# A change to a kernel

A Trainium2 kernel in raw Bass. Each change is traced through the code before it is run; then its result is given, and at the end why.

## The inputs

From the reference program:

~~~python
D_MODEL = 1024
BATCH = 1
SEQ = 1024
DEPTH = 1
D_MIX = D_MODEL
M_HEADS = 4
M_DH = 96
M_W = M_HEADS * M_DH
M_CHUNK = 64
M_CONV = 4
A_HEADS = 6
A_KV = 2
A_DH = 64
A_W = A_HEADS * A_DH
A_KVW = A_KV * A_DH
WINDOW = 128
S_HEADS = 4
S_DH = 64
S_W = S_HEADS * S_DH
S_BLOCK = 128
EPS = 1e-6
SPLITS = (M_W, M_W, M_HEADS, M_HEADS, M_W,
          A_W, A_KVW, A_KVW, A_W,
          S_W, S_W, S_W, S_W)
N_IN = int(sum(SPLITS))
OFFSETS = tuple(int(o) for o in np.cumsum(SPLITS)[:-1])
DEPTH_2 = 2
N_EVEN = (DEPTH_2 + 1) // 2
N_ODD = DEPTH_2 // 2
NSA_HEADS = 8
HEAD_DIM = 64
KV_GROUPS = 2
HEADS_PER_GROUP = NSA_HEADS // KV_GROUPS
N_BRANCH = 3
CMP_BLOCK = 32
CMP_STRIDE = 16
CMP_HIDDEN = 128
SEL_BLOCK = 64
SEL_TOPK = 8
WINDOW_2 = 512
Q_BLOCK = 128
FORCE_BONUS = 1e4
NEG = -1e30
POOL_WIDTH = D_MODEL // 2
POOL_WINDOWS = (2, 4, 8, 16)
POOL_GROUPS = len(POOL_WINDOWS)
POOL_GROUP_DIM = POOL_WIDTH // POOL_GROUPS
NSA_WIDTH = NSA_HEADS * HEAD_DIM
CONV_WIDTH = 31
def setup_inputs(seed=0):
    out = dict(first_inputs(seed))
    for name, value in second_inputs(seed + 1).items():
        if name != "x":
            out[name + "_2"] = value
    return out
def setup_inputs(seed=0):
    import zlib
    import numpy as np
    out = dict(_drawn_inputs(seed))
    spreads = {}
    factors = {'g_post': 2.948,
     'm_conv_b': 6.396,
     'm_b_i': 64.0,
     'm_norm_g': 4.623,
     'm_skip': 7.615,
     'a_sinks': 43.937,
     'cmp_pos_k_2': 29.645,
     'conv_b_pw1_2': 6.078,
     'conv_b_dw_2': 3.332,
     'conv_ln_b_2': 6.388,
     'conv_b_pw2_2': 3.951,
     'cmp_pos_v_2': 3.131}
    for name, (base, spread) in spreads.items():
        noise = np.random.default_rng([zlib.crc32(name.encode()), seed]).standard_normal(out[name].shape)
        drawn = base * np.exp(spread * noise) if base else spread * noise
        out[name] = __import__('jax').numpy.asarray(drawn.astype(out[name].dtype))
    for name, factor in factors.items():
        out[name] = (out[name] * factor).astype(out[name].dtype)
    return out
~~~

## The kernel

This version passes the check below. Parts that the changes do not touch are left out, as marked.

~~~python
import concourse.bass as bass
from concourse import mybir
from contextlib import ExitStack
F32 = mybir.dt.float32
F32R = mybir.dt.float32r
ALU = mybir.AluOpType
ACT = mybir.ActivationFunctionType
AX = mybir.AxisListType
P = 128
S = 1024
D = 1024
KC = D // P
TB = S // P
EPS = 1e-6
LN_EPS = 1e-5
NEG = -1e30
BIGF = 3e38
M_H, M_D, M_CONV = 4, 96, 4
M_W = M_H * M_D
A_H, A_D, A_W, A_KVW = 6, 64, 384, 128
S_H, S_D, S_W = 4, 64, 256
C_MU, C_MVG, C_MZ = 0, M_W, 2 * M_W + 2 * M_H
C_AQ = C_MZ + M_W
C_AK = C_AQ + A_W
C_AZ = C_AK + 2 * A_KVW
C_SQ = C_AZ + A_W
C_SK, C_SV, C_SZ = C_SQ + S_W, C_SQ + 2 * S_W, C_SQ + 3 * S_W
VGW = M_W + 2 * M_H
N_H, N_G, N_D = 8, 2, 64
N_CMP = 63
FF = 2816
FC = FF // P
CONV_W = 31
HALF = (1024 + CONV_W - 1) // 2
N_EVEN, N_ODD = 16, 15
GC = 256
G_N = FF // GC
G_T = 3 * G_N
SLOT = KC * VGW
(V_C, V_BMOD, V_GPRE, V_GPOST, V_MIX, V_FFN, V_BPW1, V_BDW, V_LNG, V_LNB, V_BPW2) = (
    0, 8, 32, 40, 48, 64, 80, 96, 104, 112, 120)
V_WDW, V_FINAL = 128, 376
V_CW, V_CB, V_NG, V_SKIP, V_PS = 384, 400, 404, 408, 412
V_POS = 416
N_COLS = 448
# ... lines 46 to 49 left out
def build(nc, x, c, w_mod, b_mod, g_pre, g_post, w_in, m_conv_w, m_conv_b, m_wq, m_wk, m_b_i, m_b_f,
# ... lines 51 to 55 left out
    with ExitStack() as ctx:
        base = (nc.sbuf_base + 31) // 32 * 32
        ARENA = 212480
        ctx.enter_context(nc.sbuf_tensor("arena", [P, ARENA // 4], F32))
        def place(name, shape, offset, dtype=F32):
            size = 4
            for n in shape[1:]:
                size *= n
            assert offset + size <= ARENA, name
            return nc.alloc_sbuf_tensor_at(name, shape, dtype, offset=base + offset)
        def sem(name):
            return ctx.enter_context(nc.semaphore(name))
        A_RING = 4 * KC * S
        A_SC = A_RING + 4 * 2 * SLOT
        A_SMALL = A_SC + 4 * 4 * S
        A_MAIN = A_SMALL + 4352
        A_BIG = A_MAIN + 4 * KC * S
        A_DISTS = A_BIG + 4 * FC * S
        xt = place("xt", [P, KC, S], 0)
        qt = place("qt", [P, N_H, S], 0, F32R)
        ring = place("ring", [P, 2, SLOT], A_RING)
        sc = place("sc", [P, 4, S], A_SC)
        cols = place("cols", [P, N_COLS], A_SMALL)
        ident = place("ident", [P, P], A_SMALL + 1792)
        ones = place("ones", [P, P], A_SMALL + 2304)
        stat = place("stat", [P, 16, 4], A_SMALL + 2816)
        misc = place("misc", [P, 288], A_SMALL + 3072)
        ht = place("ht", [P, KC, S], A_MAIN)
# ... lines 84 to 93 left out
        PASSES = ((0, 0), (1, 0), (0, 1))
# ... lines 95 to 97 left out
        ps = ctx.enter_context(nc.psum_tensor("ps", [P, 4096], F32))
        def bank(b, n=1):
            return ps[:, 512 * b:512 * (b + n)]
        def part(a, shape=None, parts=P):
            n = 1
            for s_ in shape:
                n *= s_
            v = big[0:parts, a:a + n]
            if len(shape) == 2:
                return v.rearrange("p (a b) -> p a b", a=shape[0])
            if len(shape) == 3:
                return v.rearrange("p (a b c) -> p a b c", a=shape[0], b=shape[1])
            return v
# ... lines 111 to 146 left out
        hid = part(21024, (2, N_CMP + 1))
        hbias = part(21152, (2,))
        cdist = part(21156, (TB, N_CMP))
        force = part(21664, (TB, 16))
        imp = part(21792, (16 * 6,))
        psum_p = part(21888, (2, 68))
        pw_rc = part(22024, (16,))
        den = part(22040, (4, 4))
        flat_ht = ht[:, :, :].rearrange("p a b -> p (a b)")
        crow = flat_ht[:, 2112:2624].rearrange("p (g n) -> p g n", g=2)
        oacc = flat_ht[:, 2624:3648].rearrange("p (i n) -> p i n", i=2)
        pt = sc[:, 2:4, :].rearrange("p a b -> p (a b)")
        w2k, w2v = misc[:, 64:192], misc[:, 192:256]
        zp = part(0, (KC, 2, HALF))
        zc = part(8432, (KC, S))
        tap_tiles = sc[:, 0:2, :].rearrange("p a b -> p (a b)")[:, 0:2 * CONV_W * 32].rearrange(
            "p (c t n) -> p c t n", c=2, t=CONV_W)
        stacked = sc[:, 2, 0:32]
        quarter_sums = [part(17648 + 512 * i, (512,)) for i in range(7)] + [sc[:, 2, 512:1024]]
        sg = part(16624, (S,))
        later = part(21616, (HALF - 1,))
        sum_taps = part(22144, (N_EVEN, KC))
        s = Signals()
        s.w_used = sem("w_used")
        s.par_in = sem("par_in")
        s.x_in = sem("x_in")
        s.small_in = sem("small_in")
        s.const_ok = sem("const_ok")
        s.stage_end = sem("stage_end")
        s.tr_done = sem("tr_done")
        s.tr_free = sem("tr_free")
        s.cols_ok = sem("cols_ok")
        s.c_act = sem("c_act")
        s.mod_done = sem("mod_done")
        s.sq_ready = sem("sq_ready")
        s.sq_used = sem("sq_used")
        s.rs_ready = sem("rs_ready")
        s.sum_done = sem("sum_done")
        s.h_mul = sem("h_mul")
        s.h_hi = sem("h_hi")
        s.h_ok = sem("h_ok")
        s.x_add = sem("x_add")
        s.w_hi = sem("w_hi")
        s.w_split = sem("w_split")
        s.act_hi = sem("act_hi")
        s.act_ready = sem("act_ready")
        s.pad_ok = sem("pad_ok")
        s.diag_ok = sem("diag_ok")
        s.conv_out = sem("conv_out")
        s.zc_ok = sem("zc_ok")
# ... lines 197 to 275 left out
        T_IN = len(tiles)
        tiles += [6, 2, 1, 1, 2, 1, 1, 1, 1]
        T_QK = len(tiles)
        tiles += [2]
        T_OUT = len(tiles)
        tiles += [2] * 4
        T_NIN = len(tiles)
        NIN_TILES = "kv_c w1 q q w1 k v u u".split()
        tiles += [{"kv_c": 1, "w1": 1, "q": 4, "k": 2, "v": 2, "u": 1}[kind] for kind in NIN_TILES]
        T_POOL = len(tiles)
        tiles += [1]
        T_MIX = len(tiles)
        tiles += [1] * 4
        T_F = []
# ... lines 290 to 296 left out
        def freed(t):
            split_before = sum(max(0, min(G_T, t - 1 - t0)) for t0 in T_F)
            if any(t0 <= t - 2 < t0 + G_T for t0 in T_F):
                return s.w_split, split_before
            return s.w_used, t - 1 - split_before
        def slot(t, parts=P):
            return ring[0:parts, t % 2, :]
        def tile_of(t, k, n):
            return slot(t)[:, 0:k * n].rearrange("p (k n) -> p k n", k=k)
        win_v = w_in[0].rearrange("(k p) n -> p k n", p=P)
        nin_v = nsa_w_in_2[0].rearrange("(k p) n -> p k n", p=P)
        STAGES = ("loaded attention_in attended mlstm_in mlstm_rows mlstm_qk mlstm_scanned mlstm_out "
                  "y_1 x_1 mixer_in mixer_attended mixer_turned x_2 x_3 convolved conv_normed x_4 x_5").split()
        def stage(eng, name):
            eng.drain().then_inc(s.stage_end, 1)
            eng.wait_ge(s.stage_end, 4 * (STAGES.index(name) + 1))
        J_IN = 0
        J_IN2 = J_IN + 3 + 3 + 3 + 2 + 4 + 2
        J_OUT = J_IN2 + 4 + 4 + 4
        J_NIN = J_OUT + 8
        J_MIX = J_NIN + 2 + 4 + 2 + 4 + 4
        J_PW2 = J_MIX + 8
        def a_slope(h):
            return 2.0 ** (-8.0 * (h + 1) / A_H)
        def n_slope(h):
            return 2.0 ** (-(h + 1))
        def unit(kind, i, h, q, k, w, v, dist=None, slope=1.0, gate=None, g=0, first=True, last=True):
            un = Unit()
            un.kind, un.i, un.h, un.q, un.k, un.w, un.v = kind, i, h, q, k, w, v
            un.dist, un.slope, un.gate, un.g = dist, slope, gate, g
            un.block = ("swa", "stick").index(kind) * TB + i if kind in ("swa", "stick") else 2 * TB + i
            un.first, un.last = first, last
            return un
        def rows_of(half):
            return slice(64 * half, 64 * half + 64)
# ... lines 332 to 381 left out
        N_NSA = len(nsa_units)
        N_SWA = len(swa_units)
        N_FIRST = N_SWA + len(stick_units)
        LAG, LAG_STICK = 2, 3
        N_PAR = 21
        N_F, N_PW = (0, FC + KC), FC
        N_A = (0, FC)
        N_DOWN = (8, 8 + 8 * G_N)
        LAST = 1 + 3 * (G_N - 1) + 1
        PE_CONV = (KC - 2, KC - 1)
        H_MUL = {0: 0, 3: 8, 5: 16, 6: 24}
        H_OK = {0: 0, 2: 8, 3: 16, 4: 24, 5: 32, 6: 40, 7: 48}
        def weights_row(n):
            return first_rows[:, n % 4, :]
        def block_end(units, i):
            return i == len(units) - 1 or units[i + 1].i != units[i].i
        x_kept = nc.dram_tensor("x_kept", [P, KC, S], F32)[:, :, :]
        block = ctx.enter_context(nc.Block())
        @block.sync
        def _(sp):
            def load(dst, src, arrived):
                sp.dma_start(dst, src).then_inc(arrived, 16)
            for half in range(2):
                load(big[:, 4096 * half:4096 * half + 4096].rearrange("p (t d) -> p t d", d=D),
                     x[0].rearrange("(t p) d -> p t d", p=P)[:, 4 * half:4 * half + 4, :], s.x_in)
            def rows(v, n, w=P):
                return v.rearrange("(a b) -> a b", b=w)
# ... lines 409 to 439 left out
            def tile(t, *pairs):
                if t >= 2:
                    sp.wait_ge(*freed(t))
                for dst, src in pairs:
                    load(dst, src, w_ready[t % 2])
            def joined(t, src, pieces):
                w, at, pairs = tile_of(t, KC, sum(n for _, n in pieces)), 0, []
                for c0, n in pieces:
                    pairs.append((w[:, :, at:at + n], src[:, :, c0:c0 + n]))
                    at += n
                tile(t, *pairs)
# ... lines 451 to 537 left out
        def _(pe):
            mm = pe.matmul
            def need(t):
                pe.wait_ge(w_ready[t % 2], arrives[t])
            def group(j):
                if j >= 2:
                    pe.wait_ge(g_free[j % 2], j // 2)
                return bank(2 * (j % 2), 2)
            def feature_chunk(j, w, kk, src, m, norm=None):
                o = group(j)
                for half in range(2):
                    for k in range(kk):
                        if norm is not None and half == 0:
                            pe.wait_ge(s.h_ok, H_OK[norm] + k + 1)
                        last = mm(o[0:m, 512 * half:512 * half + 512], w(k), src(k)[:, 512 * half:512 * half + 512],
                                  start=k == 0, stop=k == kk - 1)
                last.then_inc(s.g_out, 1)
            def used():
                pe.drain().then_inc(s.w_used, 1)
            pe.wait_ge(s.const_ok, 2)
            pe.wait_ge(s.par_in, 16 * N_PAR)
            for i, (n, o) in enumerate(((128, 0), (128, 128), (128, 256), (32, V_CW), (32, V_POS))):
                last = pe.transpose(ps[:, o:o + n], sc[0:n, 0, P * i:P * i + P], ident[0:n, 0:n])
            last.then_inc(s.tr_done, 1)
            pe.wait_ge(s.x_in, 32)
            for k in range(KC):
                b = 2 + 2 * (k % 2)
                if k >= 2:
                    pe.wait_ge(s.tr_free, k - 1)
                for t in range(TB):
                    last = pe.transpose(ps[:, 512 * b + P * t:512 * b + P * t + P],
                                        big[:, D * t + P * k:D * t + P * k + P], ident[:, :])
                last.then_inc(s.tr_done, 1)
            def norm_sum(n):
                pe.wait_ge(s.sq_used, 8 * n + 8)
                for half in range(2):
                    last = mm(bank(6 + half), ones[:, :], sc[:, 2, 512 * half:512 * half + 512], start=True, stop=True)
                last.then_inc(s.sum_done, 1)
            norm_sum(0)
            pe.wait_ge(s.w_used, KC)
            for n in range(24):
                last = mm(ps[:, 512 + n:513 + n], mod_sum[:, P * n:P * n + P], ones[:, 0:1], start=True, stop=True)
            last.then_inc(s.mod_done, 1)
            stage(pe, "loaded")
            hs = lambda k: ht[:, k, :]
            j = [J_IN]
            def wide(t, n, c0, m, count, norm=None):
                w = tile_of(t, KC, n)
                for i in range(count):
                    feature_chunk(j[0], lambda k: w[:, k, c0 + m * i:c0 + m * i + m], KC, hs, m,
                                  norm if i == 0 else None)
                    j[0] += 1
            def tokens(t, n, c0, m, per, stride):
                w = tile_of(t, KC, n)
                for i in range(TB // per):
                    o = group(j[0])
                    for b in range(per):
                        for k in range(KC):
                            last = mm(o[:, stride * b:stride * b + m], ht[:, k, P * (per * i + b):P * (per * i + b) + P],
                                      w[:, k, c0:c0 + m], start=k == 0, stop=k == KC - 1)
                    last.then_inc(s.g_out, 1)
                    j[0] += 1
# ... lines 600 to 606 left out
            def attention(units, n0, lag):
                N = len(units)
# ... lines 609 to 747 left out
            def compressed_tokens(kv):
                for g in range(2):
                    pe.wait_ge(s.cmp_hid, 2 * kv + g + 1)
                    if kv:
                        pe.wait_ge(s.cmp_copied, g + 1)
                    o = (3584, 3136)[g]
                    if kv == 0:
                        last = mm(ps[:, o:o + N_CMP], w2k, hid[:, g, 0:N_CMP], start=True, stop=True)
                    else:
                        last = mm(ps[0:N_CMP, o:o + 64], hid[:, g, 0:N_CMP], w2v, start=True, stop=True)
                    last.then_inc(s.cmp_h2, 1)
# ... lines 759 to 822 left out
            def n_heads(i):
                t = nsa_turn[i]
                pe.wait_ge(s.o_made, i + 1)
                pe.wait_ge(s.n_copied, t - 1)
                for c_ in range(4):
                    last = pe.transpose(ps[:, 2048 + 512 * (t % 2) + P * c_:2048 + 512 * (t % 2) + P * c_ + P],
                                        oacc[:, i % 2, P * c_:P * c_ + P], ident[:, :])
                last.then_inc(s.n_turned, 1)
# ... lines 831 to 853 left out
            def product(t0, j0, norm=None, src=hs):
                for i in range(4):
                    t = t0 + i
                    need(t)
                    w = tile_of(t, KC, 256)
                    for m in range(2):
                        feature_chunk(j0 + 2 * i + m, lambda k: w[:, k, P * m:P * m + P], KC, src, P,
                                      norm if i + m == 0 else None)
                    used()
# ... lines 863 to 880 left out
            def split_mm(o, part_, w, rows, start, stop):
                return mm(o, w, rows, start=start and part_ == 0, stop=stop and part_ == 2)
# ... lines 883 to 922 left out
            def ffn(l, norm):
                gates_and_ups(l, 0, 0, norm)
                with nc.tensor.Fori(0, (G_N - 1) // 2) as i:
                    for r in range(2):
                        gates_and_ups(l, i, 1 + r)
                        downs(l, i, r, True)
                downs(l, 0, G_N - 1, False)
# ... lines 930 to 937 left out
            def tap_sums(c_, parity):
                n = PE_CONV[c_]
                for t in range(CONV_W):
                    plane, m = (t + parity) % 2, (t + parity) // 2
                    for i in range(4):
                        rows = slice(32 * i, 32 * i + 32)
                        j_ = t % 4
                        last = mm(bank(4 * parity + i)[32 * j_:32 * j_ + 32, :], tap_tiles[rows, c_, t, :],
                                  zp[rows, n, plane, m:m + 512], start=t < 4, stop=t >= CONV_W - 4)
                last.then_inc(s.conv_out, 1)
            def fold(c_, parity):
                pe.wait_ge(s.conv_taken, 2 * c_ + parity + 1)
                for i in range(4):
                    last = mm(bank(4 * parity)[32 * i:32 * i + 32, :], stacked, quarter_sums[4 * parity + i],
                              start=True, stop=True)
                last.then_inc(s.fold_out, 1)
# ... lines 954 to 966 left out
            for k in range(KC):
                if k in PE_CONV:
                    pe.wait_ge(s.zc_ok_pe, 2 * PE_CONV.index(k) + 2)
                else:
                    pe.wait_ge(s.zc_ok, k + 1)
                for half in range(2):
                    last = mm(bank(2 + half), ones[:, :], zc[:, k, 512 * half:512 * half + 512],
                              start=k == 0, stop=k == KC - 1)
            last.then_inc(s.mean_done, 1)
            stage(pe, "convolved")
            for k in range(KC):
                pe.wait_ge(s.sq_ready, 8 * 5 + k + 1)
                for half in range(2):
                    last = mm(bank(6 + half), ones[:, :], sc[:, k % 2, 512 * half:512 * half + 512],
                              start=k == 0, stop=k == KC - 1)
                last.then_inc(s.sq_used, 1)
            stage(pe, "conv_normed")
            product(T_PW2, J_PW2, norm=5)
            norm_sum(6)
            stage(pe, "x_4")
            ffn(1, 6)
            norm_sum(7)
            stage(pe, "x_5")
            pe.wait_ge(s.h_ok, H_OK[7] + 8)
            for t in range(TB):
                if t >= 2:
                    pe.wait_ge(s.out_ready, t - 1)
                for k in range(KC):
                    last = pe.transpose(ps[:, 1024 * (t % 2) + P * k:1024 * (t % 2) + P * k + P],
                                        ht[:, k, P * t:P * t + P], ident[:, :])
                last.then_inc(s.ft_done, 1)
        @block.scalar
        def _(a):
            f = a.activation
            chained = [0]
            def chain(ins):
                chained[0] += 1
                ins.then_inc(s.act_chain, 1)
                a.wait_ge(s.act_chain, chained[0])
            a.wait_ge(s.cols_ok, 1)
            f(misc[:, 8:16], cols[:, V_C:V_C + 8], ACT.Silu).then_inc(s.c_act, 1)
            def square(n, k, src):
                if 8 * n + k >= 2:
                    a.wait_ge(s.sq_used, 8 * n + k - 1)
                f(sc[:, k % 2, :], src[:, k, :], ACT.Square).then_inc(s.sq_ready, 1)
            def root(n, eps=EPS):
                if n == 5:
                    a.wait_ge(s.sq_used, 8 * n + 8)
                else:
                    a.wait_ge(s.sum_done, n + 1 - (n > 5))
                f(sc[:, 3, :], bank(6, 2), ACT.Sqrt, bias=eps, scale=1.0 / D).then_inc(s.rs_ready, 1)
            for k in range(KC):
                a.wait_ge(s.tr_free, k + 1)
                if k == 0:
                    a.wait_ge(s.tr_done, 1)
                square(0, k, xt)
            root(0)
            stage(a, "loaded")
            for k in range(KC):
                a.wait_ge(s.h_mul, k + 1)
                f(ht[:, k, :], ht[:, k, :], ACT.Identity, bias=misc[:, 16 + k:17 + k]).then_inc(s.h_ok, 1)
            def copy_out(j, jobs):
                for outs, m, per, stride, pieces, funcs, scale in jobs:
                    a.wait_ge(s.g_out, j + 1)
                    src = bank(2 * (j % 2), 2)[0:m, :]
# ... lines 1032 to 1053 left out
            def copy_pt(n, un):
                a.wait_ge(s.pt_done, n + 1)
                if n >= 2:
                    a.wait_ge(s.pv_done, n - 1)
                e = min(P, un.w)
                blocks = (un.w + P - 1) // P
                f(sc[0:e, 2 + n % 2, 0:P * blocks], ps[0:e, 2048:2048 + P * blocks], ACT.Copy).then_inc(s.pt_copied, 1)
            def soft_attention(units, n0):
                N = len(units)
                for i in range(N + LAG):
                    if i < N:
                        un, n = units[i], n0 + i
                        a.wait_ge(s.l_done, n + 1)
                        r = stat[:, n % 16, :]
                        row = weights_row(n)[:, 0:un.w]
                        f(r[:, 3:4], misc[:, 2 + un.h:3 + un.h], ACT.Exp, bias=r[:, 0:1])
                        f(row, row, ACT.Exp, bias=r[:, 0:1], scale=-1.0, accum_out=r[:, 1:2]).then_inc(s.exp_done, 1)
                    if i >= LAG:
                        copy_pt(n0 + i - LAG, units[i - LAG])
            def stick_attention(units, n0):
                N = len(units)
# ... lines 1075 to 1104 left out
            chain(f(hr(2), hr(2), ACT.Exp, scale=-1.0))
            f(hr(2), hr(2), ACT.Ln, bias=1.0).then_inc(s.rows_b, 1)
            a.wait_ge(s.rows_c, 1)
            f(sc[32:36, 0, :], sc[32:36, 0, :], ACT.Exp)
# ... lines 1109 to 1112 left out
            for n in range(2 * M_H):
                a.wait_ge(s.qk_done, n + 1)
                dst = mq[:, n, :] if n < M_H else mkt[:, n - M_H, :]
                f(dst, ps[0:M_D, 1024 * (n % 2):1024 * (n % 2) + 1024], ACT.Copy,
                  scale=M_D ** -0.5 if n < M_H else 1.0).then_inc(s.qk_copied, 1)
            stage(a, "mlstm_qk")
            for t in range(TB):
# ... lines 1120 to 1131 left out
            a.wait_ge(s.ms_sum, 1)
            f(mst[:, 3], mst[:, 2], ACT.Sqrt, bias=EPS, scale=1.0 / M_D).then_inc(s.ms_root, 1)
            stage(a, "mlstm_out")
            for k in range(KC):
# ... lines 1136 to 1141 left out
            for k in range(KC):
                a.wait_ge(s.x_add, k + 1)
                square(2, k, xt)
            a.dma_start(x_kept, xt[:, :, :]).then_inc(s.x_spilled, 16)
            root(2)
            stage(a, "x_1")
            def queries(j, i):
                a.wait_ge(s.g_out, j + 1)
                if i == 0:
                    a.wait_ge(s.x_spilled, 16)
                src = bank(2 * (j % 2), 2)
                f(qt[0:64, i, :], src[0:64, :], ACT.Copy, scale=N_D ** -0.5 / n_slope(i)).then_inc(s.q_high, 1)
                f(qt[64:128, 4 + i, :], src[64:128, :], ACT.Copy, scale=N_D ** -0.5 / n_slope(i + 4)).then_inc(s.q_high, 1)
            def keys(j, br):
                a.wait_ge(s.g_out, j + 1)
                src = bank(2 * (j % 2), 2)
                for g in range(2):
                    for half in range(2):
                        last = f(kt[64 * half:64 * half + 64, 4 * br + g, :], src[64 * g:64 * g + 64, :], ACT.Copy)
                last.then_inc(s.k_high, 1)
            def hidden_values(kv):
                a.wait_ge(s.cmp_bias, kv + 1)
                if kv:
                    a.wait_ge(s.cmp_h2, 2)
                for g in range(2):
                    f(hid[:, g, 0:N_CMP], ps[:, 2048 + 512 * g:2048 + 512 * g + N_CMP], ACT.Gelu_apprx_tanh,
                      bias=hbias[:, kv:kv + 1]).then_inc(s.cmp_hid, 1)
            for kv, pairs in enumerate((pairs_k, pairs_v)):
                j = J_NIN + kv
# ... lines 1171 to 1189 left out
            def n_exps(un):
                a.wait_ge(s.n_biased, un.n + 1)
                r = stat[:, un.n % 16, :]
                if un.kind == "cmp":
                    for m in range(4):
                        row = crow[:, un.g, 64 * m:64 * m + N_CMP]
                        last = f(row, row, ACT.Exp, bias=r[:, m:m + 1], scale=-1.0)
                    last.then_inc(s.c_exp, 1)
                else:
                    row = ht[:, 4 + un.row % 4, 0:un.w]
                    f(row, row, ACT.Exp, bias=r[:, 0:1], scale=-1.0).then_inc(s.n_exp, 1)
            def n_copies(un):
                for m, (_, blocks) in enumerate(un.pieces):
                    t, p_ = un.turn + m, un.piece + m
                    a.wait_ge(s.n_turned, t + 1)
                    if p_ >= 4:
                        a.wait_ge(s.n_summed, p_ - 3)
                    f(pt[:, 512 * (p_ % 4):512 * (p_ % 4) + P * blocks],
                      ps[:, 2048 + 512 * (t % 2):2048 + 512 * (t % 2) + P * blocks], ACT.Copy).then_inc(s.n_copied, 1)
            for step in range(N_NSA + 6):
                if step < N_NSA:
                    n_exps(nsa_units[step])
                if step == N_NSA:
                    a.dma_start(xt[:, :, :], x_kept).then_inc(s.x_back, 16)
                if 0 <= step - 2 < N_NSA:
                    n_copies(nsa_units[step - 2])
# ... lines 1216 to 1222 left out
            for g in range(4):
                a.wait_ge(s.pool_mm, g + 1)
                f(ht[:, 4 + g, :], ps[:, 2048 + 1024 * (g % 2):3072 + 1024 * (g % 2)], ACT.Copy,
                  scale=cols[:, V_PS + g:V_PS + g + 1]).then_inc(s.pool_copied, 1)
            stage(a, "mixer_turned")
            def product_squares(n, j0):
                for k in range(KC):
                    j = j0 + k
                    a.wait_ge(g_free[j % 2], j // 2 + 1)
                    square(n, k, xt)
                root(n)
            product_squares(3, J_MIX)
            stage(a, "x_2")
            def gates(l, i, group_):
                for m in range(2):
                    n = N_F[l] + 2 * group_ + m
                    a.wait_ge(s.gate_out, i * 4 + (n + 1))
                    if group_:
                        a.wait_ge(s.act_ready, i * 4 + (N_A[l] + 2 * group_ + m - 1))
                    f(sc[:, m, :], bank(2 * m, 2), ACT.Silu).then_inc(s.gate_free, 1)
            def ffn(l, norm):
                for k in range(KC):
                    a.wait_ge(s.h_mul, H_MUL[norm] + k + 1)
                    f(h_part[0][:, k, :], sc[:, k % 2, :], ACT.Copy).then_inc(s.h_hi, 1)
                gates(l, 0, 0)
                with nc.scalar.Fori(0, (G_N - 1) // 2) as i:
                    for r in range(2):
                        gates(l, i, 1 + r)
                for k in range(KC):
                    a.wait_ge(s.down_free, N_DOWN[l] + 8 * (G_N - 1) + k + 1)
                    square(norm + 1, k, xt)
                root(norm + 1)
# ... lines 1255 to 1257 left out
            for n in range(KC):
                a.wait_ge(s.gate_out, N_PW + n + 1)
                a.wait_ge(s.up_free, N_PW + n + 1)
                f(sg, bank(0, 2), ACT.Sigmoid, bias=cols[:, V_BPW1 + 8 + n:V_BPW1 + 9 + n]).then_inc(s.gate_free, 1)
            for c_, n in enumerate(PE_CONV):
                for parity in range(2):
# ... lines 1264 to 1267 left out
                for parity in range(2):
                    a.wait_ge(s.fold_out, 2 * c_ + parity + 1)
                    f(zc[:, n, :].rearrange("p (m two) -> p two m", two=2)[:, parity, :], bank(4 * parity), ACT.Identity,
                      bias=cols[:, V_BDW + n:V_BDW + n + 1]).then_inc(s.zc_ok_pe, 1)
            a.wait_ge(s.mean_done, 1)
            f(sc[:, 2, :], bank(2, 2), ACT.Copy, scale=1.0 / D).then_inc(s.mean_copied, 1)
            stage(a, "convolved")
            for k in range(KC):
# ... lines 1276 to 1278 left out
            for k in range(KC):
                a.wait_ge(s.h_mul, H_MUL[5] + k + 1)
                f(ht[:, k, :], zc[:, k, :], ACT.Silu, bias=cols[:, V_LNB + k:V_LNB + k + 1],
                  scale=cols[:, V_LNG + k:V_LNG + k + 1]).then_inc(s.h_ok, 1)
            stage(a, "conv_normed")
            product_squares(6, J_PW2)
# ... lines 1285 to 1293 left out
        def _(v):
# ... lines 1295 to 1297 left out
            def chain(ins):
                chained[0] += 1
                ins.then_inc(s.dve_chain, 1)
                v.wait_ge(s.dve_chain, chained[0])
            def paired(ins):
                chained[0] += 1
                ins.then_inc(s.dve_chain, 1)
                v.wait_ge(s.dve_chain, chained[0] - 1)
# ... lines 1306 to 1308 left out
            def sum_square(n, k):
                v.wait_ge(s.sq_ready, 8 * n + k + 1)
                if k == 0:
                    v.tensor_copy(sc[:, 2, :], sc[:, 0, :]).then_inc(s.sq_used, 1)
                else:
                    v.wait_ge(s.sq_used, 8 * n + k)
                    tt(sc[:, 2, :], sc[:, 2, :], sc[:, k % 2, :], add).then_inc(s.sq_used, 1)
            def added_and_squared(n, put):
                for k in range(KC + 1):
                    if k < KC:
                        put(k)
                    if k >= 1:
                        sum_square(n, k - 1)
            v.wait_ge(s.tr_done, 1)
            v.tensor_copy(cols[:, :], ps[:, 0:N_COLS]).then_inc(s.cols_ok, 1)
            def turned(k):
                v.wait_ge(s.tr_done, k + 2)
                v.tensor_copy(xt[:, k, :], bank(2 + 2 * (k % 2), 2)).then_inc(s.tr_free, 1)
            added_and_squared(0, turned)
            v.wait_ge(s.cols_ok, 1)
            v.wait_ge(s.small_in, 96)
            v.wait_ge(s.c_act, 1)
            for k in range(KC):
                v.wait_ge(w_ready[k % 2], arrives[k])
                w = slot(k)[:, 0:3 * D]
                if k == 0:
                    ts(mod_sum, w, misc[:, 8:9], None, mul).then_inc(s.w_used, 1)
                else:
                    v.wait_ge(s.w_used, k)
                    stt(mod_sum, w, misc[:, 8 + k:9 + k], mod_sum, mul, add).then_inc(s.w_used, 1)
            v.tensor_scalar(misc[:, 56:62], misc[:, 2:8], -1.0, None, mul)
            v.wait_ge(s.mod_done, 1)
            chain(tt(misc[:, 16:40], ps[:, 512:536], cols[:, V_BMOD:V_BMOD + 24], add))
            stt(misc[:, 40:48], misc[:, 24:32], 1.0, cols[:, V_GPRE:V_GPRE + 8], add, mul)
            tt(misc[:, 48:56], misc[:, 32:40], cols[:, V_GPOST:V_GPOST + 8], mul)
            def root(n):
                v.wait_ge(s.rs_ready, n + 1)
                chain(v.reciprocal(sc[:, 3, :], sc[:, 3, :]))
            def scaled(src, g0, dst, gains=cols, made=s.h_ok):
                for k in range(KC):
                    stt(dst[:, k, :], src[:, k, :], gains[:, g0 + k:g0 + k + 1], sc[:, 3, :], mul, mul).then_inc(made, 1)
            root(0)
            stage(v, "loaded")
            scaled(xt, 40, ht, misc, s.h_mul)
            stage(v, "attention_in")
            def block_out(un, n):
                src = bank(6 + un.block % 2)
                t = slice(P * un.i, P * un.i + P)
                v.wait_ge(s.pv_done, n + 1)
                z = (az if un.kind == "swa" else sz)[:, :, t]
                tt(z, src[:, 0:P * z.shape[1]].rearrange("p (c t) -> p c t", t=P), z, mul).then_inc(s.o_free, 1)
            def divided(n, un):
                r = stat[:, n % 16, :]
                row = weights_row(n)[:, 0:un.w]
                v.wait_ge(s.exp_done, n + 1)
                chain(tt(r[:, 1:2], r[:, 1:2], r[:, 3:4], add))
                chain(v.reciprocal(r[:, 2:3], r[:, 1:2]))
                ts(row, row, r[:, 2:3], None, mul).then_inc(s.e_done, 1)
            def selection(i, g):
# ... lines 1368 to 1381 left out
            def soft_attention(units, n0):
                N = len(units)
# ... lines 1384 to 1399 left out
            def stick_attention(units, n0):
                N = len(units)
# ... lines 1402 to 1434 left out
            ts(hr(0), ps[0:4, 0:1024], misc[0:4, 0:1], None, add)
            ts(hr(1), ps[0:4, 1024:2048], misc[0:4, 1:2], None, add).then_inc(s.rows_a, 1)
            v.memset(hr(4), 1.0)
            chain(v.memset(sc[:, 0, :], 0.0))
# ... lines 1439 to 1456 left out
            for t in range(TB):
                v.wait_ge(s.ktok_done, t + 1)
                o = 2048 + 512 * (t % 2)
                tt(mk[:, t], ps[:, o:o + M_W].rearrange("p (h d) -> p h d", h=M_H),
                   rc[:, t, 96:100].unsqueeze(2).to_broadcast([P, M_H, M_D]), mul).then_inc(s.ktok_copied, 1)
            stage(v, "mlstm_qk")
            for t in range(TB):
# ... lines 1464 to 1467 left out
                sl = lambda b: ps[:, 512 * b:512 * b + 512].rearrange("p (h n) -> p h n", h=M_H)
                tt(row, sl(2 + t % 2), tri[:, :].unsqueeze(1).to_broadcast([P, M_H, P]), add).then_inc(s.md_done, 1)
                v.wait_ge(s.mexp_done, t + 1)
                tt(row, sl(t % 2), row, mul).then_inc(s.ms_weighted, 1)
# ... lines 1472 to 1491 left out
            v.wait_ge(s.ms_root, 1)
            chain(v.reciprocal(f1, f3))
            tt(hn[:, :, 0:M_D], hn[:, :, 0:M_D], wide(f1), mul).then_inc(s.ht_ready, 1)
            for n in range(2 * M_H):
# ... lines 1496 to 1499 left out
                    v.wait_ge(s.ms_root, 1)
                tmp = sc[0:M_D, 3, c_]
                stt(tmp, ps[0:M_D, 512 * (n % 2):512 * (n % 2) + 512], cols[0:M_D, V_NG + h:V_NG + h + 1],
                    cu[:, h, c_], mul, add).then_inc(s.ht_copied, 1)
                v.wait_ge(s.ht_copied, n + 1)
                tt(mz[:, h, c_], tmp, mz[:, h, c_], mul)
            stage(v, "mlstm_out")
            for k in range(KC):
                sum_square(1, k)
            root(1)
            stage(v, "y_1")
            def first_added(k):
                chain(stt(ht[:, k, :], ht[:, k, :], misc[:, 48 + k:49 + k], sc[:, 3, :], mul, mul))
                tt(xt[:, k, :], xt[:, k, :], ht[:, k, :], add).then_inc(s.x_add, 1)
            added_and_squared(2, first_added)
            root(2)
            stage(v, "x_1")
            scaled(xt, V_MIX, ht)
            v.wait_ge(s.pw_made, 1)
            v.reciprocal(pw_rc, pw_rc)
            def queries_low(j, i):
                src = bank(2 * (j % 2), 2)
                v.wait_ge(s.q_high, 2 * i + 1)
                stt(qt[64:128, i, :], src[0:64, :], N_D ** -0.5 / n_slope(i), qt[0:64, i, :].bitcast(F32), mul, sub)
                v.wait_ge(s.q_high, 2 * i + 2)
                stt(qt[0:64, 4 + i, :], src[64:128, :], N_D ** -0.5 / n_slope(i + 4), qt[64:128, 4 + i, :].bitcast(F32),
                    mul, sub).then_inc(g_free[j % 2], 1)
            def keys_low(j, br, count):
                src = bank(2 * (j % 2), 2)
                v.wait_ge(s.k_high, count)
                for g in range(2):
                    rows = slice(64 * g, 64 * g + 64)
                    for half in range(2):
                        ins = tt(kt[64 * half:64 * half + 64, 4 * br + 2 + g, :], src[rows, :],
                                 kt[rows, 4 * br + g, :].bitcast(F32), sub)
                ins.then_inc(g_free[j % 2], 1)
            def compressed_bias(kv):
                v.wait_ge(s.cmp_h1, kv + 1)
                v.tensor_copy(hbias[:, kv:kv + 1], ps[:, 3072:3073]).then_inc(s.cmp_bias, 1)
# ... lines 1539 to 1582 left out
            def c_normed(un):
                n = 2 * un.i + un.g
                row = crow[:, un.g, :].rearrange("p (r n) -> p r n", r=4)[:, :, 0:N_CMP]
                d = den[:, un.g, :]
                v.wait_ge(s.c_exp, n + 1)
                chain(v.tensor_reduce(d, row, AX.X, add))
                if un.i == 0:
                    chain(ts(d, d, 1e-30, None, mx))
                chain(v.reciprocal(d, d))
                tt(row, row, d.unsqueeze(2).to_broadcast([P, 4, N_CMP]), mul).then_inc(s.c_normed, 1)
                v.wait_ge(s.c_normed, n + 1)
                chain(v.tensor_reduce(psum_p[:, un.g, 4:4 + N_CMP], row.rearrange("p r n -> p n r"), AX.X, add))
# ... lines 1595 to 1626 left out
            stage(v, "mixer_turned")
            def add_product(j0, bias, norm):
                def put(k):
                    j = j0 + k
                    v.wait_ge(s.g_out, j + 1)
                    src = bank(2 * (j % 2), 2)
                    if bias is None:
                        ins = tt(xt[:, k, :], src, xt[:, k, :], add)
                    else:
                        ins = stt(xt[:, k, :], src, cols[:, bias + k:bias + k + 1], xt[:, k, :], add, add)
                    ins.then_inc(g_free[j % 2], 1)
                added_and_squared(norm, put)
                root(norm)
# ... lines 1640 to 1642 left out
            def split_tile(l, i, q):
                t = T_F[l] + q
                v.wait_ge(w_ready[t % 2], i * 48 + arrives[t])
                raw = slot(t)[:, 0:KC * GC]
                v.tensor_copy(w_part[0][:, t % 2, :], raw).then_inc(s.w_hi, 1)
                v.wait_ge(s.w_hi, i * 6 + (G_T * l + q + 1))
                tt(w_part[1][:, t % 2, :], raw, w_part[0][:, t % 2, :].bitcast(F32), sub).then_inc(s.w_split, 1)
            def hidden(l, i, group_):
                for m in range(2):
                    n, c_ = N_F[l] + 2 * group_ + m, N_A[l] + 2 * group_ + m
                    v.wait_ge(s.up_out, i * 4 + (n + 1))
                    v.wait_ge(s.gate_free, i * 4 + (n + 2))
                    row = sc[:, 2 + m, :]
                    hi, lo = (act_part[p_][:, group_ % 2, m, :] for p_ in range(2))
                    tt(row, bank(4 + 2 * m, 2), sc[:, m, :], mul).then_inc(s.up_free, 1)
                    v.wait_ge(s.up_free, i * 4 + (n + 2))
                    v.tensor_copy(hi, row).then_inc(s.act_hi, 1)
                    v.wait_ge(s.act_hi, i * 4 + (c_ + 1))
                    tt(lo, row, hi.bitcast(F32), sub).then_inc(s.act_ready, 1)
            def add_down(l, i, group_, k):
                v.wait_ge(s.down_out, i * 16 + (N_DOWN[l] - 8 + 8 * group_ + k + 1))
                v.wait_ge(s.down_free, i * 16 + (N_DOWN[l] + 8 * (group_ - 1) + k + 1))
                tt(xt[:, k, :], bank(2 * (k % 4), 2), xt[:, k, :], add).then_inc(s.down_free, 1)
            def middle(l, i, group_, add_before=True):
                q = 3 * group_ - 1
                split_tile(l, i, q)
                if add_before:
                    for k in range(KC):
                        add_down(l, i, group_ - 2, k)
                split_tile(l, i, q + 1)
                v.wait_ge(s.gate_out, i * 4 + (N_F[l] + 2 * group_ + 2))
                split_tile(l, i, q + 2)
                hidden(l, i, group_)
            def ffn(l, norm, gain):
                t0 = T_F[l]
                split_tile(l, 0, 0)
                for k in range(KC + 1):
                    if k < KC:
                        if k >= 2:
                            v.wait_ge(s.h_ok, H_OK[norm] + k - 1)
                        stt(sc[:, k % 2, :], xt[:, k, :], cols[:, gain + k:gain + k + 1], sc[:, 3, :], mul, mul)\
                            .then_inc(s.h_mul, 1)
                    if k >= 1:
                        v.wait_ge(s.h_hi, 8 * l + k)
                        tt(h_part[1][:, k - 1, :], sc[:, (k - 1) % 2, :], h_part[0][:, k - 1, :].bitcast(F32), sub)\
                            .then_inc(s.h_ok, 1)
                split_tile(l, 0, 1)
                hidden(l, 0, 0)
                middle(l, 0, 1, add_before=False)
                middle(l, 0, 2)
                with nc.vector.Fori(0, (G_N - 3) // 2) as i:
                    for r in range(2):
                        middle(l, i, 3 + r)
# ... lines 1696 to 1714 left out
            def gated(n):
                v.wait_ge(s.up_out, N_PW + n + 1)
                v.wait_ge(s.gate_free, N_PW + n + 2)
                halves = zp[:, n, :, HALF - 512:].rearrange("p two m -> p m two")
                stt(halves, bank(2, 2).rearrange("p (m two) -> p m two", two=2), cols[:, V_BPW1 + n:V_BPW1 + n + 1],
                    sg.rearrange("p (m two) -> p m two", two=2), add, mul).then_inc(s.up_free, 1)
            def differences(n, rest):
                even, odd = zp[:, n, 0, :], zp[:, n, 1, :]
                v.wait_ge(s.up_free, N_PW + n + 2)
                chain(tt(rest, even[:, 1:], odd[:, 0:HALF - 1], sub))
                return tt(even, even, odd, sub)
            def convolve(n, steps):
# ... lines 1727 to 1729 left out
                for t in steps:
# ... lines 1731 to 1738 left out
                    else:
                        m = t - N_EVEN
                        if m < N_ODD:
                            paired(stt(other_ if m < N_ODD - 1 else out[:, 1, :], later[:, m:m + 512], tap(2 * m + 1, n),
                                       other_, mul, add))
                        ins = stt(acc if m < N_EVEN - 1 else out[:, 0, :], even[:, m:m + 512], tap(2 * m, n), acc, mul, add)
                        if m < N_EVEN - 1:
                            (paired if m < N_ODD - 1 else chain)(ins)
                        else:
                            ins.then_inc(s.zc_ok, 1)
            STEPS = 2 * N_EVEN
            gated(0)
            convolve(0, range(0, 24)); gated(1); convolve(0, range(24, STEPS))
            convolve(1, range(0, 20)); gated(2); convolve(1, range(20, STEPS))
            convolve(2, range(0, 14)); gated(3); convolve(2, range(14, STEPS))
            convolve(3, range(0, 12)); gated(4); convolve(3, range(12, STEPS))
            convolve(4, range(0, 8)); gated(5); convolve(4, range(8, STEPS))
            gated(6); convolve(5, range(0, 28)); gated(7); convolve(5, range(28, STEPS))
            stage(v, "convolved")
            v.wait_ge(s.mean_copied, 1)
            for k in range(KC):
                tt(zc[:, k, :], zc[:, k, :], sc[:, 2, :], sub).then_inc(s.xc_done, 1)
            root(5)
            for k in range(KC):
                tt(zc[:, k, :], zc[:, k, :], sc[:, 3, :], mul).then_inc(s.h_mul, 1)
            stage(v, "conv_normed")
            add_product(J_PW2, V_BPW2, 6)
            stage(v, "x_4")
            ffn(1, 6, V_FFN + 8)
            stage(v, "x_5")
            scaled(xt, V_FINAL, ht)
        @block.gpsimd
        def _(g):
            chained = [0]
            def chain(ins):
                chained[0] += 1
                ins.then_inc(s.pool_chain, 1)
                g.wait_ge(s.pool_chain, chained[0])
            def select(o, pattern, op, fill, base, mult):
                return g.affine_select(out=o, in_=o, pattern=pattern, compare_op=op, fill=fill, base=base,
                                       channel_multiplier=mult)
            g.memset(sc[:, 0, 384:512], 0.0).then_inc(s.const_ok, 1)
            g.memset(ones[:, :], 1.0)
            chain(g.memset(ident[:, :], 0.0))
            select(ident[:, :], [[-1, P]], ALU.not_equal, 1.0, 0, 1).then_inc(s.const_ok, 1)
            dist = ht[:, 0, 0:256]
            chain(g.iota(dist, [[-1, 256]], base=P, channel_multiplier=1, allow_small_or_imprecise_dtypes=True))
# ... lines 1786 to 1859 left out
_INS = ["x", "c", "w_mod", "b_mod", "g_pre", "g_post", "w_in", "m_conv_w", "m_conv_b", "m_wq", "m_wk", "m_b_i", "m_b_f",
# ... lines 1861 to 1864 left out
_OUTS = [((1, S, D), "float32")]
def kernel(**inputs):
# ... lines 1867 to 1872 left out
    for name in _INS:
        a = _np.ascontiguousarray(inputs[name])
        arrays[f"in_{name}_dram"] = a
        args.append(nc.dram_tensor(f"in_{name}_dram", a.shape, _mybir.dt.from_np(a.dtype), kind="ExternalInput").ap())
    for i, (shape, dtype) in enumerate(_OUTS):
        dt = _mybir.dt.from_np(_np.dtype(dtype))
        args.append(nc.dram_tensor(f"out_{i}_dram", shape, dt, kind="ExternalOutput").ap())
# ... lines 1880 to 1883 left out
~~~

## The check

Each version is built for the chip and then run in the instruction-level simulator with its race detector on. The run must end, and the outputs must be finite and agree with the reference within bounds. A version can fail by a data race, a semaphore race, a deadlock, NaN or inf, wrong values, a read of memory that it has not written, or a refusal by the build. The simulator fills memory that was never written with NaN and refuses most reads of bytes that still belong to an earlier tile.

## Change 1, to the kernel above

~~~diff
--- before.py
+++ after.py
@@ -156,6 +156,7 @@
         crow = flat_ht[:, 2112:2624].rearrange("p (g n) -> p g n", g=2)
         oacc = flat_ht[:, 2624:3648].rearrange("p (i n) -> p i n", i=2)
         pt = sc[:, 2:4, :].rearrange("p a b -> p (a b)")
+        root_sum, root_col = misc[:, 272:280], misc[:, 280:288]
         w2k, w2v = misc[:, 64:192], misc[:, 192:256]
         zp = part(0, (KC, 2, HALF))
         zc = part(8432, (KC, S))
@@ -181,6 +182,8 @@
         s.sq_ready = sem("sq_ready")
         s.sq_used = sem("sq_used")
         s.rs_ready = sem("rs_ready")
+        s.rs_made = sem("rs_made")
+        s.rs_wide = sem("rs_wide")
         s.sum_done = sem("sum_done")
         s.h_mul = sem("h_mul")
         s.h_hi = sem("h_hi")
@@ -568,11 +571,18 @@
                     last = pe.transpose(ps[:, 512 * b + P * t:512 * b + P * t + P],
                                         big[:, D * t + P * k:D * t + P * k + P], ident[:, :])
                 last.then_inc(s.tr_done, 1)
+            def spread(n):
+                pe.wait_ge(s.rs_made, n + 1)
+                for t in range(TB):
+                    last = mm(ps[:, 3072 + P * t:3072 + P * t + P], root_col[:, t:t + 1].to_broadcast([P, P]), ident[:, :],
+                              start=True, stop=True)
+                last.then_inc(s.rs_wide, 1)
             def norm_sum(n):
                 pe.wait_ge(s.sq_used, 8 * n + 8)
-                for half in range(2):
-                    last = mm(bank(6 + half), ones[:, :], sc[:, 2, 512 * half:512 * half + 512], start=True, stop=True)
+                for t in range(TB):
+                    last = mm(ps[:, 3072 + t:3073 + t], sc[:, 2, P * t:P * t + P], ones[:, 0:1], start=True, stop=True)
                 last.then_inc(s.sum_done, 1)
+                spread(n)
             norm_sum(0)
             pe.wait_ge(s.w_used, KC)
             for n in range(24):
@@ -976,10 +986,11 @@
             stage(pe, "convolved")
             for k in range(KC):
                 pe.wait_ge(s.sq_ready, 8 * 5 + k + 1)
-                for half in range(2):
-                    last = mm(bank(6 + half), ones[:, :], sc[:, k % 2, 512 * half:512 * half + 512],
-                              start=k == 0, stop=k == KC - 1)
+                for t in range(TB):
+                    last = mm(ps[:, 3072 + t:3073 + t], sc[:, k % 2, P * t:P * t + P], ones[:, 0:1],
+                              start=k + t == 0, stop=k == KC - 1, skip_group_check=True)
                 last.then_inc(s.sq_used, 1)
+            spread(5)
             stage(pe, "conv_normed")
             product(T_PW2, J_PW2, norm=5)
             norm_sum(6)
@@ -1014,7 +1025,7 @@
                     a.wait_ge(s.sq_used, 8 * n + 8)
                 else:
                     a.wait_ge(s.sum_done, n + 1 - (n > 5))
-                f(sc[:, 3, :], bank(6, 2), ACT.Sqrt, bias=eps, scale=1.0 / D).then_inc(s.rs_ready, 1)
+                f(root_sum, ps[:, 3072:3072 + TB], ACT.Sqrt, bias=eps, scale=1.0 / D).then_inc(s.rs_ready, 1)
             for k in range(KC):
                 a.wait_ge(s.tr_free, k + 1)
                 if k == 0:
@@ -1343,10 +1354,11 @@
             tt(misc[:, 48:56], misc[:, 32:40], cols[:, V_GPOST:V_GPOST + 8], mul)
             def root(n):
                 v.wait_ge(s.rs_ready, n + 1)
-                chain(v.reciprocal(sc[:, 3, :], sc[:, 3, :]))
+                v.reciprocal(root_col, root_sum).then_inc(s.rs_made, 1)
+                v.wait_ge(s.rs_wide, n + 1)
             def scaled(src, g0, dst, gains=cols, made=s.h_ok):
                 for k in range(KC):
-                    stt(dst[:, k, :], src[:, k, :], gains[:, g0 + k:g0 + k + 1], sc[:, 3, :], mul, mul).then_inc(made, 1)
+                    stt(dst[:, k, :], src[:, k, :], gains[:, g0 + k:g0 + k + 1], bank(6, 2), mul, mul).then_inc(made, 1)
             root(0)
             stage(v, "loaded")
             scaled(xt, 40, ht, misc, s.h_mul)
@@ -1509,7 +1521,7 @@
             root(1)
             stage(v, "y_1")
             def first_added(k):
-                chain(stt(ht[:, k, :], ht[:, k, :], misc[:, 48 + k:49 + k], sc[:, 3, :], mul, mul))
+                chain(stt(ht[:, k, :], ht[:, k, :], misc[:, 48 + k:49 + k], bank(6, 2), mul, mul))
                 tt(xt[:, k, :], xt[:, k, :], ht[:, k, :], add).then_inc(s.x_add, 1)
             added_and_squared(2, first_added)
             root(2)
@@ -1680,7 +1692,7 @@
                     if k < KC:
                         if k >= 2:
                             v.wait_ge(s.h_ok, H_OK[norm] + k - 1)
-                        stt(sc[:, k % 2, :], xt[:, k, :], cols[:, gain + k:gain + k + 1], sc[:, 3, :], mul, mul)\
+                        stt(sc[:, k % 2, :], xt[:, k, :], cols[:, gain + k:gain + k + 1], bank(6, 2), mul, mul)\
                             .then_inc(s.h_mul, 1)
                     if k >= 1:
                         v.wait_ge(s.h_hi, 8 * l + k)
@@ -1760,7 +1772,7 @@
                 tt(zc[:, k, :], zc[:, k, :], sc[:, 2, :], sub).then_inc(s.xc_done, 1)
             root(5)
             for k in range(KC):
-                tt(zc[:, k, :], zc[:, k, :], sc[:, 3, :], mul).then_inc(s.h_mul, 1)
+                tt(zc[:, k, :], zc[:, k, :], bank(6, 2), mul).then_inc(s.h_mul, 1)
             stage(v, "conv_normed")
             add_product(J_PW2, V_BPW2, 6)
             stage(v, "x_4")
~~~

### Trace

1. Hunks in order.
- New views `root_sum = misc[:, 272:280]` and `root_col = misc[:, 280:288]`.
- New semaphores `rs_made` and `rs_wide`.
- PE: new `spread(n)` waits `rs_made >= n + 1`, writes 1024 columns of banks 6 and 7 in eight matmuls, and increments `rs_wide`. `norm_sum(n)` now makes eight one-column outputs at ps 3072..3079 (bank 6), increments `sum_done`, then calls `spread(n)`.
- PE, norm 5: one-column outputs accumulated over k, then `spread(5)`.
- ScalarE `root`: reads ps 3072:3080 and writes `root_sum`.
- VectorE `root`: reciprocal into `root_col` with `rs_made`, then waits `rs_wide >= n + 1`.
- `scaled`, `first_added`, `ffn` and the `zc` multiply read `bank(6, 2)` instead of `sc[:, 3, :]`.

2. Do the new views fit? `misc` is [P, 288], so 272:288 ends exactly at its edge. It starts at A_SMALL + 3072 and takes 1152 bytes, to 4224, below 4352. The printed `misc` users reach 64:192, 192:256 and 8:62. Other users of 272:288 would be in left-out lines and are not guessed at. `root_sum` is written by the ScalarE Sqrt before VectorE reads it under `rs_ready`. `root_col` is written by the reciprocal before PE reads it under `rs_made`.

3. Is the column sum right? The stationary operand `sc[:, 2, P*t:P*t+P]` is [128 features, 128 tokens] and the moving one is `ones[:, 0:1]`. lhsT.T @ rhs gives [128 tokens, 1], the sum over partitions for token 128t+p, placed in column t. Eight columns cover 1024 tokens. Each has start=True, which clears the bank's written-bits but not the data, as the Trainium skill's PSUM page states; nothing accumulates later, so columns 0..6 survive column 7's clear.

4. Is the spread right? lhsT is `root_col[:, t]` broadcast to [128, 128], so lhsT[k, m] = r[k]. With the identity as rhs, out[m, n] = r[n]. That is the token's root on every partition. Columns 3072+128t for t = 0..7 reach 4096. Each output is 128 columns inside one bank (t 0..3 in bank 6, 4..7 in bank 7). The operands are fp32 in SBUF, and the output is fp32 in PSUM.

5. Does `spread` overwrite sums that ScalarE is still reading? ScalarE's Sqrt increments `rs_ready` on completion. VectorE waits for it before the reciprocal, and PE waits for `rs_made`. That chain orders the read of 3072:3080 before the overwrite.

6. Norm 5 accumulation: at k=0, only t=0 has start=True (`start=k + t == 0`). It clears bank 6 on all quadrants. t=1..7 find clear bits and overwrite, and later k add. That is the one-start idiom for groups with disjoint columns. ScalarE then waits `sq_used >= 48`, set by the last of the eight matmuls in k=7.

7. Now the order of the waits at the first norm, with values. PE, in program order:
- transposes, then `norm_sum(0)`: wait `sq_used >= 8`; eight matmuls; `sum_done` becomes 1; `spread(0)`: `pe.wait_ge(s.rs_made, n + 1)`, that is `rs_made >= 1`;
- only afterwards `pe.wait_ge(s.w_used, KC)`, the 24 modulation matmuls, and `last.then_inc(s.mod_done, 1)`.

8. Who raises `rs_made` to 1? Its only printed increment is in VectorE's `root`: `v.reciprocal(root_col, root_sum).then_inc(s.rs_made, 1)`. VectorE's program order is:
- `added_and_squared(0, turned)`, which takes `sq_used` to 8;
- waits on `cols_ok`, `small_in`, `c_act`;
- the KC weight tiles, taking `w_used` to 8;
- `v.wait_ge(s.mod_done, 1)`;
- the `misc` operations, then `root(0)`.
So the reciprocal that would raise `rs_made` stands behind a wait on `mod_done >= 1`.

9. Could anything else raise `mod_done`? The printed increment is PE's, after `norm_sum(0)`. VectorE consumes the result in `ps[:, 512:536]` right after the wait, and the values come from PE's modulation matmuls, so no other engine can supply it. Does another stream break the cycle? ScalarE gets `sum_done >= 1`, does `root(0)`, raises `rs_ready` to 1, then stands in `stage(a, "loaded")` at `stage_end >= 4`. It raises neither semaphore. PE waits for `rs_made` at 0 and VectorE waits for `mod_done` at 0. Each increment stands after the other's wait on an in-order stream. In the code before the change `norm_sum(0)` did not wait on VectorE's root, so PE went on to the modulation; the added call closes the cycle.

10. Does something fail before that? PE's writes before the block are transposes into banks 0 and 2..5, released by `tr_done`, and bank 6 is touched only by the eight sum matmuls. ScalarE reads it after `sum_done`; VectorE's first `bank(6, 2)` read is later than the cycle. The `sc[:, 2]` reads follow `sq_used >= 8`. No earlier conflict shows.

11. The remaining places, briefly. For norm 2, `first_added` reads banks 6 and 7 while PE waits for all the sums (`sq_used >= 24`) before writing bank 6; the last k's read precedes its sum. In `ffn`, the up products for m=1 use banks 6 and 7, and their PE lines are partly left out; the first product needs all eight `h_ok`, each raised after its `h_mul`. The `zc` multiply takes one PSUM input and one SBUF input, which VectorE may do. In norm 5, `spread(5)` stands before the stage, and the reciprocal in VectorE's `root(5)` waits only for ScalarE's Sqrt, so there is no cycle there.

12. Weighing: the arithmetic and the bank use of the new path hold in the printed lines. The cycle of steps 7 to 9 is met on every schedule, at the first norm: PE at `rs_made >= 1`, VectorE at `mod_done >= 1`. A build refusal of the broadcast stationary operand has no supporting rule. The forecast is that the run stops without finishing.

Verdict before the run: it deadlocks (chance of passing: 2 in 100).

### Result

The version deadlocked.

~~~text
DeadlockException: Deadlock detected!
simulate(): machine quiescent with 44 timeline(s) still parked — deadlock:
  core 0 I-10961: parked on SemWait { wait: SyncWait { sync_type: semaphore, id: 110, ant_name: Some("mod_done"), wait_mode: sem_ge_imm, wait_value: Some(1), wait_reg: None }, receive_overhead_ns: 7 }
  core 0 I-128: parked on SemWait { wait: SyncWait { sync_type: semaphore, id: 100, ant_name: Some("w_used"), wait_mode: sem_ge_imm, wait_value: Some(9), wait_reg: None }, receive_overhead_ns: 0 }
  core 0 I-14821: parked on SemWait { wait: SyncWait { sync_type: semaphore, id: 105, ant_name: Some("stage_end"), wait_mode: sem_ge_imm, wait_value: Some(4), wait_reg: None }, receive_overhead_ns: 8 }
  core 0 I-460: parked on SemWait { wait: SyncWait { sync_type: semaphore, id: 114, ant_name: Some("rs_made"), wait_mode: sem_ge_imm, wait_value: Some(1), wait_reg: None }, receive_overhead_ns: 29 }
[cut]
~~~

## Trying a fix

Steps 7 to 9 found this fault. I-460 is PE parked on rs_made at 1, inside norm_sum(0), and I-10961 is VectorE parked on mod_done at 1. The waits on stage_end at 4 and w_used at 9 fit streams stalled behind these two. The message is cut after I-460.

~~~diff
--- before.py
+++ after.py
@@ -584,9 +584,9 @@
                 last.then_inc(s.sum_done, 1)
                 spread(n)
-            norm_sum(0)
             pe.wait_ge(s.w_used, KC)
             for n in range(24):
                 last = mm(ps[:, 512 + n:513 + n], mod_sum[:, P * n:P * n + P], ones[:, 0:1], start=True, stop=True)
             last.then_inc(s.mod_done, 1)
+            norm_sum(0)
             stage(pe, "loaded")
             hs = lambda k: ht[:, k, :]
~~~

VectorE raises w_used to 8 without needing sum_done, so PE can issue the modulation and raise mod_done before norm_sum(0) waits on rs_made. VectorE then reaches root(0). No count changes, and sc[:, 2, :] stays unwritten by the printed lines until the stage ends. The other printed norms show no such cycle. What remains open is a left-out user of misc columns 272 to 288 or of banks 6 and 7, so a hidden second fault is possible. Chance of passing: 76 in 100.

The patched version passed the check.

The run confirms that the cycle is gone and that the rest of the change holds in the simulator; the patched version was not run on a chip. The patch cures the fault but orders more than needed: the eight sum matmuls and ScalarE's `root(0)` now stand behind `w_used >= 8` and the modulation matmuls. By the printed lines, moving `spread(0)` alone behind the modulation matmuls would break the cycle too and leave the sum matmuls where they were.

## Why change 1 failed

The rule comes from the code: where each of two in-order streams waits for an increment that the other issues later, neither wait can be met.

Before the change `norm_sum(0)` waited only for `sq_used >= 8`, which VectorE raises before its wait on `mod_done`, so PE always went on to the modulation.

The Trainium skill's hang page names unsatisfiable semaphore waits as a usual cause of kernel hangs, so a chip would be expected to hang too (not run).

The trace in hindsight. The forecast before the run was right, and steps 7 to 9 decided it.

Step 2's list of printed `misc` users is incomplete: columns 0 to 7 are used too, as in `misc[:, 2:8]` and `misc[0:4, 0:1]`. They do not touch 272:288, so its conclusion stands.

The recounts agree: `misc` ends at 3072 + 1152 = 4224 of 4352, norm 5 needs `sq_used` 48, and norm 2 needs 24.

Step 11 says "the first product needs all eight `h_ok`"; that rests partly on `gates_and_ups`, which is left out. Step 12 had no rule for the broadcast stationary operand. The failing version was built and reached the simulator, and the patched version passed with the same operand, so the build and the values are settled in the simulator. The patched version also settles the one-start accumulation of step 6 there, though not on a chip.

To carry over. When a helper gains a wait on another engine, check every call of it: list what the caller's stream still has to signal after the call, and whether the awaited engine needs one of those signals, directly or through another engine, before its own increment. The first call may sit in a different order from the rest.
